# Two transformer layers, then two hybrid convolution and attention layers, 256 tokens

A Trainium2 kernel in Tile, and a series of changes to it. Each change is traced through the code, then its result is given.

The kernel runs 256 tokens of width 1024 through an attention layer, a retention layer, their gated feed-forward blocks and two hybrid layers. Weights stream through SBUF as high and low parts (`whi`, `wlo`), `gemm_col` and `gemm_k` accumulate products in eight PSUM banks, and the scalar and vector engines run the epilogues. Each epilogue or attention unit is a Python generator on a heap keyed by estimated PE time, so a `yield` with a delay decides where its next matmuls and transposes fall in the traced order. The PE is under `tc.manual_schedule` and keeps that order. The framework tracks every tile access, sets the semaphores between engines, and passes a tag's slot on only after all accessors of the earlier tile.

## The inputs

The reference program's inputs, by name, type and shape:

~~~text
x: float32 [1, 256, 1024]
c: float32 [1, 1024]
ada_w: float32 [2, 1024, 6144]
ada_b: float32 [2, 6144]
norm_gains: float32 [2, 2, 1024]
att_w_qkv: float32 [1, 1024, 3072]
att_w_o: float32 [1, 1024, 1024]
ret_w_in: float32 [1, 1024, 6144]
ret_gn: float32 [1, 2048]
ret_w_o: float32 [1, 2048, 1024]
ffn_w_gate_up: float32 [2, 1024, 5632]
ffn_w_down: float32 [2, 2816, 1024]
final_norm: float32 [1024]
norm_g_2: float32 [2, 1024]
w_in_2: float32 [2, 1024, 11168]
b_gate_2: float32 [2, 3072]
conv_w_2: float32 [2, 3, 512]
conv_b_2: float32 [2, 512]
q_a_norm_g_2: float32 [2, 256]
w_uq_2: float32 [2, 256, 768]
kv_a_norm_g_2: float32 [2, 128]
w_ukv_2: float32 [2, 128, 1024]
mla_q_norm_g_2: float32 [2, 96]
mla_k_norm_g_2: float32 [2, 96]
dil_q_norm_g_2: float32 [2, 3, 64]
dil_k_norm_g_2: float32 [2, 3, 64]
w_out_a_2: float32 [2, 512, 1024]
w_out_b_2: float32 [2, 512, 1024]
w_out_c_2: float32 [2, 512, 1024]
w_o_2: float32 [2, 1024, 1024]
~~~

## The kernel

This version passes the check below. Parts that the changes do not touch are left out, as marked.

~~~python
import heapq
import math
from contextlib import ExitStack
import numpy as np
import concourse.bass as bass
import concourse.tile as tile
from concourse import mybir
F32 = mybir.dt.float32
F32R = mybir.dt.float32r
AF = mybir.ActivationFunctionType
ALU = mybir.AluOpType
AX = mybir.AxisListType
PS = bass.MemoryType.PSUM
D = 1024
S = 256
DFF = 2816
NIN = 11168
NEG = -1e30
BIG = 1e30
RAW, WB = 2, 8
AT0, DSM, DAT, GT = 8, 2, 2, 2
C1, C2 = 2, 3
R_L0, R_FFN, R_L1 = 2, 0.56, 0.66
PRI = 150
# ... lines 25 to 27 left out
D_DQ, D_SOFTD, D_Z, D_MERGE = 7.82, 6.65, 10.24, 2.46
SP_SB, SP_MB, SP_MLA, SP_DIL = 2.6, 2.6, 13.0, 4.5
def _r(a, b):
    return list(range(a, b))
QKV0 = [_r(0, 512) + _r(1024, 1536)]
QKV_BLOCKS = [_r(2048, 2560), _r(512, 1024), _r(1536, 2048), _r(2560, 3072)]
RET_BLOCKS = [_r(i * 512, i * 512 + 512) for i in range(12)]
FFN_BLOCKS = [_r(i * 256, i * 256 + 256) + _r(DFF + i * 256, DFF + i * 256 + 256) for i in range(11)]
IN_BLOCKS = [_r(2048, 2464)]
# ... lines 37 to 43 left out
B_CONV, B_GA, B_DIL, B_ZB, B_GB, B_ZC, B_GC = 1, 5, 7, 19, 20, 22, 23
UQ_BLOCKS = [_r(0, 768)]
UKV_BLOCKS = [[h * 128 + j for h in range(8) for j in range(64)]
# ... lines 47 to 60 left out
def pack(W, blocks):
    K = W.shape[0]
# ... lines 63 to 68 left out
FULL = [_r(0, 1024)]
C_QA, C_KVA, C_CW, C_CB, C_DQ, C_DK, NCOL = 0, 2, 3, 15, 19, 22, 25
def col(v):
    return v.reshape(-1, 128).T
# ... lines 73 to 111 left out
def constants():
    f = np.float32
    o = {}
    i = np.arange(128)
    diag = np.where(i[None, :] <= i[:, None], 0.0, NEG)
    o["k_causal"] = np.concatenate([diag, np.zeros((128, 128)), diag], axis=1).astype(f)
    st = (i[:, None] < i[None, :]) * 1.0
    o["k_strict"] = np.concatenate([st, st], axis=1).astype(f)
    o["k_sq"] = np.concatenate([np.eye(128), np.where(i[:, None] >= i[None, :], -1.0, 0.0),
                                -np.ones((128, 128)), np.ones((128, 128))], axis=1).astype(f)
    def rope(d):
        inv = f(10000.0) ** (-np.arange(0, d, 2, dtype=f) / f(d))
        ang = np.arange(S, dtype=f)[:, None] * inv[None, :].astype(f)
        c, s = np.cos(ang), np.sin(ang)
        t = np.stack([c, s, -s], axis=1).astype(f)
        return np.ascontiguousarray(t.reshape(2, 128, 3, d // 2).transpose(1, 0, 2, 3).reshape(128, -1))
    o["k_rope64"] = rope(64)
    o["k_rope256"] = rope(256)
    o["k_rope32"] = rope(32)
    dec = np.zeros((128, 4, 384))
    for h in range(4):
        lg = math.log(1.0 - 2.0 ** (-5.0 - h))
        d = i[None, :] - i[:, None]
        dg = np.where(d >= 0, np.exp(lg * np.maximum(d, 0)), 0.0) / 16.0
        cr = np.exp(lg * (128 + d)) / 16.0
        dec[:, h] = np.concatenate([dg, cr, dg], axis=1)
    o["k_decay"] = dec.reshape(128, -1).astype(f)
    n = 24
    m = 2.0 ** (-8.0 * np.arange(1, n + 1) / n).reshape(3, 8)
    dist = (i[:, None] + 128 - np.arange(256)[None, :])
    tab = np.zeros((8, 128, 3, 256))
    for gi, dl in enumerate((1, 4, 16)):
        ok = (dist >= 0) & (dist % dl == 0) & (dist // dl <= 128)
        for h in range(8):
            tab[h, :, gi] = np.where(ok, -m[gi, h] * dist * 8.0, NEG)
    o["k_dil"] = tab.reshape(8, 128, 768).astype(f)
    return o
def plan_weights():
    out = []
    def add(key, K, blocks):
        for lst in chunks_of(K, blocks):
            out.extend((key, s) for s in lst)
    add("w_qkv0", D, QKV0)
    add("w_qkv", D, QKV_BLOCKS)
    add("w_ao", D, FULL)
    add("w_gu0", D, FFN_BLOCKS)
    add("w_dn0", DFF, FULL)
    add("w_ret", D, RET_BLOCKS)
    add("w_ro", 2048, FULL)
    add("w_gu1", D, FFN_BLOCKS)
    add("w_dn1", DFF, FULL)
    for l in range(2):
        ch = chunks_of(D, IN_BLOCKS)
        def blk(a, b):
            for lst in ch[a:b]:
                out.extend((f"w_in{l}", s) for s in lst)
        blk(0, 2)
        blk(2, C1)
        add(f"w_uq{l}", 256, UQ_BLOCKS)
        blk(C1, C2)
        add(f"w_ukv{l}", 128, UKV_BLOCKS)
        blk(C2, B_GA + 2)
        add(f"w_out_a{l}", 512, FULL)
        blk(B_DIL, B_GB + 2)
        add(f"w_out_b{l}", 512, FULL)
        blk(B_ZC, B_GC + 2)
        add(f"w_out_c{l}", 512, FULL)
        add(f"w_o{l}", D, FULL)
    return out
def pieces_of(spec):
    step = max(1, 1024 // spec[3])
    return [(k, min(step, spec[2] - k)) for k in range(0, spec[2], step)]
def us32(n):
    return max(0.214, n * 0.00168)
class Job:
    def __init__(self, gen):
        self.gen, self.done = gen, False
class Kern:
    def __init__(self, tc, ctx, a):
        self.tc, self.nc, self.a, self.ctx = tc, tc.nc, a, ctx
        nc = tc.nc
        self.T, self.V, self.A, self.G = nc.tensor, nc.vector, nc.scalar, nc.gpsimd
        self.base = ctx.enter_context(tc.tile_pool(name="base", bufs=1))
        self.wp = ctx.enter_context(tc.tile_pool(name="wp", bufs=WB))
        self.hp = ctx.enter_context(tc.tile_pool(name="hp", bufs=1))
        self.wk = ctx.enter_context(tc.tile_pool(name="wk", bufs=2))
        self.pp = ctx.enter_context(tc.tile_pool(name="pp", bufs=8, space=PS))
        self.n = 0
        self.now, self.heap, self.inside = 0.0, [], False
        self.bg, self.rate, self.credit = [], 1.0, 0.0
        self.last_ada = None
        self.plan, self.emitted, self.taken, self.out, self.ready = plan_weights(), 0, 0, 0, {}
    def nm(self, s):
        self.n += 1
        return f"{s}_{self.n}"
    def bank(self):
        return self.pp.tile([128, 512], F32, tag="p", name=self.nm("p"))
    def pool(self, name):
        return self.tc.tile_pool(name=self.nm(name), bufs=1, reuse_waits="tile")
    def bcast(self, tl, src):
        self.nc.sync.dma_start(tl, src.partition_broadcast(128))
    def mm(self, out, lhsT, rhs, first=True, last=True, us=0.214, skip=False):
        self.now += us
        self.T.matmul(out, lhsT=lhsT, rhs=rhs, start=first, stop=last, skip_group_check=skip)
    def tr(self, out, in_):
        self.now += 0.109
        self.T.transpose(out, in_, self.ident)
    def push(self, job, d):
        self.n += 1
        heapq.heappush(self.heap, (self.now + d, self.n, job))
    def spawn(self, gen, delay=0.0):
        job = Job(gen)
        if delay > 0:
            self.push(job, delay)
        else:
            self.step(job)
        return job
    def step(self, job):
        was, self.inside = self.inside, True
        try:
            self.push(job, next(job.gen))
        except StopIteration:
            job.done = True
        self.inside = was
    def tick(self):
        if self.inside:
            return
        while self.heap and self.heap[0][0] <= self.now:
            self.step(heapq.heappop(self.heap)[2])
    def wait(self, *jobs):
        for job in jobs:
            while not job.done:
                due, _, j = heapq.heappop(self.heap)
                self.now = max(self.now, due)
                self.step(j)
    def raw(self, ap, L):
        r = self.wp.tile([128, 2048], F32, tag="raw", bufs=RAW, name=self.nm("raw"))
        self.nc.sync.dma_start(r[:, :L], ap)
        return r
    def flat(self, key, off, L):
        return self.a[key][off:off + 128 * L].rearrange("(p l) -> p l", p=128)
    def pump(self, limit=99):
        while self.emitted < len(self.plan) and limit > 0:
# ... lines 255 to 261 left out
            for k, m in ps:
                hi = self.wp.tile([128, 1024], F32R, tag="whi", name=self.nm("whi"))
                lo = self.wp.tile([128, 1024], F32R, tag="wlo", name=self.nm("wlo"))
# ... lines 265 to 284 left out
    def free(self, n=1):
        self.out -= n
        self.pump()
# ... lines 288 to 294 left out
    def mm3(self, ps, h, w, first, last, n):
# ... lines 296 to 301 left out
        self.tick()
    def gemm_col(self, h, key, chunks, epi, b0=0, sub=None, group=1):
        jobs = []
        for g0 in range(0, len(chunks), group):
            blocks = []
            for bi in range(g0, min(g0 + group, len(chunks))):
                lst = chunks[bi]
                blocks.append((bi, lst[0][3], lst[-1][1] + lst[-1][2],
                               [p for s in lst for p in self.take(key, s)]))
            group = 1 if group > 1 and g0 + group >= group else group
            for t in range(2):
                for bi, n, kt, ws in blocks:
                    subs = sub or [(0, n)]
                    for si, (s0, s1) in enumerate(subs):
                        ps = self.bank()
                        for k0, nk, wh, wl in ws:
                            for k in range(k0, k0 + nk):
                                self.mm3(ps[:, :s1 - s0], h(k, t),
                                         (wh[:, k - k0, s0:s1], wl[:, k - k0, s0:s1]), k == 0, k == kt - 1, s1 - s0)
                            if t == 1 and si == len(subs) - 1:
                                self.free()
                        jobs.append(self.spawn(epi(b0 + bi, t, s0, ps[:, :s1 - s0])))
                        self.tick()
        return jobs
# ... lines 326 to 328 left out
        def go(w, t):
            k0, nk, wh, wl = w
            for k in range(k0, k0 + nk):
                for n in range(2):
                    sl = slice(n * 512, n * 512 + 512)
                    self.mm3(ps[t][n], h(k, t), (wh[:, k - k0, sl], wl[:, k - k0, sl]), k == 0, k == kt - 1, 512)
# ... lines 335 to 352 left out
    def rstd(self, ss, n, eps):
        self.V.tensor_scalar(ss, ss, eps, None, ALU.add)
        self.G.tensor_tensor(ss, ss, self.mh[:, :n], ALU.pow)
    def split(self, hi, lo, src, scale=None):
        if scale is None:
            self.A.copy(hi, src)
            self.V.tensor_tensor(lo, src, hi.bitcast(F32), ALU.subtract)
        else:
            self.A.activation(hi, src, AF.Copy, scale=scale)
            self.V.scalar_tensor_tensor(lo, src, scale, hi.bitcast(F32), ALU.mult, ALU.subtract)
    def trs(self, rows, m, w=128):
        pt = self.bank()
        for k in range(m):
            self.tr(pt[:, k * 128:k * 128 + 128], rows[:, k * 128:k * 128 + 128])
        return pt[:, :m * 128].rearrange("p (k n) -> p k n", n=128)
    def new_hT(self):
        hT = [(self.hp.tile([128, 8, 128], F32R, tag=f"hh{t}", name=self.nm("hh")),
               self.hp.tile([128, 8, 128], F32R, tag=f"hl{t}", name=self.nm("hl"))) for t in range(2)]
        return hT
    def mean_sq(self, t, both=False):
        ss = self.wk.tile([128, 2], F32, tag="ss", bufs=4, name=self.nm("ss"))
        junk = self.wk.tile([128, D], F32, tag="xn", name=self.nm("junk"))
        for n in range(2):
            sl = slice(n * 512, n * 512 + 512)
            if both and n:
                self.V.tensor_tensor_reduce(junk[:, sl], self.x[t][:, sl], self.x[t][:, sl], 1.0 / 1024, 0.0,
                                            ALU.mult, ALU.add, ss[:, n:n + 1])
                continue
            self.A.activation(junk[:, sl], self.x[t][:, sl], AF.Square, scale=1.0 / 32, accum_out=ss[:, n:n + 1])
        self.V.tensor_scalar(ss[:, 0:1], ss[:, 0:1], ss[:, 1:2], 1e-6, ALU.add, ALU.add)
        self.G.tensor_tensor(ss[:, 0:1], ss[:, 0:1], self.mh[:, 0:1], ALU.pow)
        return ss[:, 0:1], junk
# ... lines 385 to 397 left out
    def first(self):
        return self.tc.high_priority(offset=PRI)
    def h_of(self, hT, jobs):
        def h(k, t):
            self.wait(jobs[t])
            return hT[t][0][:, k], hT[t][1][:, k]
        return h
    def residual(self, t, ps, gate):
        for n in range(2):
# ... lines 407 to 410 left out
            tmp = self.wk.tile([128, 512], F32, tag="rtmp", name=self.nm("res"))
            self.V.tensor_tensor(tmp, ps[n], gate[:, sl], ALU.mult)
            self.V.tensor_tensor(self.x[t][:, sl], self.x[t][:, sl], tmp, ALU.add)
    def ada(self, pool, l, v):
        job = Job(None)
        self.bg.append(self.ada_steps(job, pool, l, v))
        return job
    def ada_steps(self, job, pool, l, v):
        acc = pool.tile([128, D], F32, tag="acc", bufs=1, name=self.nm("acc"))
        self.G.memset(acc, 0.0)
        self.nc.sync.dma_start(acc[0:1, :], self.a["ada_b"][l * 6 + v:l * 6 + v + 1, :])
        job.out = tl = pool.tile([128, D], F32, tag="ABGABF"[v], name=self.nm("bc"))
# ... lines 423 to 432 left out
        hi, lo = (pool.tile([128, D], F32R, tag=x, name=self.nm(x)) for x in ("acch", "accl"))
# ... lines 434 to 448 left out
    def finish(self, *jobs):
        for job in jobs:
            while job.gen is None:
                self.feed()
            self.wait(job)
        return [job.out for job in jobs]
    def rotary(self, out, src, tab, t, nh, half):
        V = self.V
        s4 = src.rearrange("p (h j d) -> p h j d", j=2, d=half)
        tmp = self.wk.tile([128, 512], F32, tag="rtmp", name=self.nm("rt"))
        t4 = tmp[:, :nh * 2 * half].rearrange("p (h j d) -> p h j d", j=2, d=half)
        cos = tab[:, t, 0, :][:, None, :].to_broadcast([128, 2 * nh, half])
        sin = tab[:, t, 1, :][:, None, :].to_broadcast([128, nh, half])
        nsin = tab[:, t, 2, :][:, None, :].to_broadcast([128, nh, half])
        V.tensor_tensor(out.rearrange("p (h d) -> p h d", d=half), src.rearrange("p (h d) -> p h d", d=half), cos, ALU.mult)
        V.tensor_tensor(t4[:, :, 0], s4[:, :, 1], nsin, ALU.mult)
        V.tensor_tensor(t4[:, :, 1], s4[:, :, 0], sin, ALU.mult)
        V.tensor_tensor(out, out, tmp[:, :nh * 2 * half], ALU.add)
    def causal_job(self, q, k, scale, aT):
        V, A = self.V, self.A
        qT, kT = q(), k()
        ps = self.bank()
        self.mm(ps[:, 0:128], qT[:, 0:128], kT[:, 0:128])
        self.mm(ps[:, 128:384], qT[:, 128:256], kT, us=0.432)
        sm = self.ph.tile([128, 384], F32, tag="sm", bufs=self.smb, name=self.nm("sm"))
        st = self.wk.tile([128, 6], F32, tag="st", bufs=8, name=self.nm("st"))
        halves = ((0, 128), (128, 384))
        for t, (c0, c1) in enumerate(halves):
            V.tensor_tensor_reduce(sm[:, c0:c1], ps[:, c0:c1], self.causal[:, c0:c1], 1.0, NEG, ALU.add, ALU.max,
                                   st[:, t:t + 1])
        V.tensor_scalar_mul(st[:, 2:4], st[:, 0:2], -scale)
        for t, (c0, c1) in enumerate(halves):
            A.activation(sm[:, c0:c1], sm[:, c0:c1], AF.Exp, bias=st[:, 2 + t:3 + t], scale=scale,
                         accum_out=st[:, 4 + t:5 + t])
        V.reciprocal(st[:, 4:6], st[:, 4:6])
        for t, (c0, c1) in enumerate(halves):
            A.activation(sm[:, c0:c1], sm[:, c0:c1], AF.Copy, scale=st[:, 4 + t:5 + t])
        yield D_SOFT if self.smb != 2 else D_SOFTM
        A.copy(aT, self.trs(sm, 3))
    def av_pair(self, v, h0, aTs):
        pv = self.bank()
        for j in range(2):
            c = (h0 + j) * 64
            self.mm(pv[64 * j:64 * j + 64, 0:256], v[:, 0, c:c + 64], aTs[j][:, 0:2, :], True, False, 0.25, True)
        for j in range(2):
            c = (h0 + j) * 64
            self.mm(pv[64 * j:64 * j + 64, 128:256], v[:, 1, c:c + 64], aTs[j][:, 2, :], False, True, 0.15, True)
        return pv[:, 0:256]
    def sb_job(self, q, k, aT):
        V, A = self.V, self.A
        qT, kT = q(), k()
        ps = self.bank()
        self.mm(ps[:, 0:256], kT[:, 0:128], qT, True, True, 0.432, True)
        self.mm(ps[:, 256:384], kT[:, 128:256], qT[:, 128:256], False, True, 0.216, True)
        e = self.ph.tile([128, 384], F32, tag="sbe", bufs=3, name=self.nm("sbe"))
        sp = self.ph.tile([128, 384], F32, tag="sm", bufs=self.smb, name=self.nm("sbs"))
        A.activation(e, ps[:, :384], AF.Abs)
        A.activation(e, e, AF.Exp, scale=-1.0)
        A.activation(e, e, AF.Ln, bias=1.0)
        V.scalar_tensor_tensor(sp, ps[:, :384], 0.0, e, ALU.max, ALU.add)
        d2 = lambda x: x.rearrange("p (j n) -> p j n", n=128)[:, 0:3:2]
        V.tensor_tensor(d2(sp), d2(sp), self.strict, ALU.mult)
        yield D_SB
        self.mm(ps[:, 0:256], self.ntri, sp[:, 0:256], False, True, 0.432, True)
        self.mm(ps[:, 128:256], self.nones, sp[:, 256:384], False, True, 0.216, True)
        self.mm(ps[:, 256:384], self.ntri, sp[:, 256:384], False, True, 0.216, True)
        A.activation(aT, ps[:, :384].rearrange("p (j n) -> p j n", n=128), AF.Exp)
        V.scalar_tensor_tensor(aT[:, 0:3:2], aT[:, 0:3:2], BIG, self.strict, ALU.min, ALU.mult)
        yield 2.5
    def startup(self, p):
        nc, V, A = self.nc, self.V, self.A
        b, a = self.base, self.a
        self.x = [b.tile([128, D], F32, name=f"x{t}") for t in range(2)]
        cc = b.tile([128, 8], F32, name="cc")
        nc.scalar.dma_start(cc, a["c"])
        self.ident = b.tile([128, 128], F32, name="ident")
        nc.scalar.dma_start(self.ident, a["k_sq"][:, 0:128])
        sq = p.tile([128, 256], F32, name="sq")
        nc.scalar.dma_start(sq, a["k_sq"][:, 128:384])
        self.ntri, self.nones = sq[:, 0:128], sq[:, 128:256]
        self.ones = p.tile([128, 128], F32, name="ones")
        V.memset(self.ones, 1.0)
        self.ones_r = p.tile([128, 128], F32R, name="ones_r")
        V.tensor_copy(self.ones_r, self.ones)
        for t in range(2):
            nc.sync.dma_start(self.x[t], a["x"][t * 128:(t + 1) * 128])
        c0 = p.tile([128, 24], F32, name="cols0")
        nc.scalar.dma_start(c0, a["cols0"])
        self.cols = b.tile([128, 2 * NCOL], F32, name="cols")
        nc.scalar.dma_start(self.cols, a["cols"])
        self.mh = b.tile([128, 8], F32, name="mh")
        V.memset(self.mh, -0.5)
        cpad = p.tile([128, 8, 32], F32, tag="acch", name="cpad")
        V.memset(cpad, 0.0)
        th = b.tile([128, 8], F32, name="cth")
        A.activation(th, cc, AF.Tanh, scale=0.5)
        self.sc = b.tile([128, 8], F32, name="csc")
        V.scalar_tensor_tensor(self.sc, th, 1.0, cc, ALU.add, ALU.mult)
        V.tensor_scalar_mul(self.sc, self.sc, 0.5)
        V.tensor_copy(cpad[:, :, 0], self.sc)
        xT = [p.tile([128, 4, 256], F32, tag=n, name="xT" + n) for n in ("A", "B")]
        for t in range(2):
            r, xn = self.mean_sq(t, True)
            V.tensor_scalar_mul(xn, self.x[t], r)
            for n in range(2):
                A.copy(xT[n][:, :, t * 128:t * 128 + 128], self.trs(xn[:, n * 512:n * 512 + 512], 4))
        hT = self.new_hT()
        ss = {}
        def load(j):
            ss[j] = []
            for i in range(2):
                w = self.ph.tile([128, 4, 256], F32, tag=("k0", "q0", "k1", "q1")[j % 2 * 2 + i], name=self.nm("as"))
                nc.sync.dma_start(w, self.flat("ada_s", j * 128 * 2048, 2048)[:, i * 1024:i * 1024 + 1024]
                                  .rearrange("p (k n) -> p k n", k=4))
                ss[j].append(w)
        def part_a(j):
            w = ss.pop(j)
            ps = self.bank()
            for k in range(8):
                q = 32 * (k % 4)
                self.mm(ps[q:q + 32, 0:256], cpad[:, k], w[k // 4][:, k % 4], k < 4, k >= 4, 0.15)
            rs = self.wk.tile([128, 512], F32, tag="rows", bufs=4, name=self.nm("rs"))
            A.copy(rs[:, 0:256], ps[:, 0:256])
            return rs
        def part_c(j, rs):
            ps = self.bank()
            for i in range(2):
                self.mm(ps[:, i:i + 1], rs[:, i * 128:i * 128 + 128], self.ones[:, 0:1], us=0.245)
            m = self.wk.tile([128, 2], F32, tag="ss", bufs=4, name=self.nm("mod"))
            V.tensor_tensor(m[:, 0:1], ps[:, 0:1], c0[:, j:j + 1], ALU.add)
            V.tensor_scalar(m[:, 1:2], ps[:, 1:2], c0[:, 8 + j:9 + j], 1.0, ALU.add, ALU.add)
            V.tensor_tensor(m[:, 1:2], m[:, 1:2], c0[:, 16 + j:17 + j], ALU.mult)
            src = xT[j // 4][:, j % 4]
            f = self.wk.tile([128, 256], F32, tag="rtmp", name=self.nm("hf"))
# ... lines 583 to 592 left out
        def part_g(j, t):
            k0, _, wh, wl = ws[j]
            for n in range(2):
                sl = slice(n * 512, n * 512 + 512)
                self.mm3(ps[t][n], (hT[t][0][:, j], hT[t][1][:, j]), (wh[:, j - k0, sl], wl[:, j - k0, sl]),
                         j == 0, j == 7, 512)
# ... lines 599 to 616 left out
    def layer0(self, lp):
        nc, V, A = self.nc, self.V, self.A
        with self.pool("l0") as p:
# ... lines 620 to 624 left out
            rope = p.tile([128, 2, 3, 32], F32, name="rope64")
            nc.sync.dma_start(rope, self.a["k_rope64"].rearrange("p (t j d) -> p t j d", t=2, j=3))
            self.causal = p.tile([128, 384], F32, name="causal0")
            nc.sync.dma_start(self.causal, self.a["k_causal"])
            self.strict = p.tile([128, 2, 128], F32, name="strict")
            nc.sync.dma_start(self.strict, self.a["k_strict"].rearrange("p (j n) -> p j n", j=2))
            h = lambda k, t: (hT[t][0][:, k], hT[t][1][:, k])
            qT = [p.tile([128, 4, 256], F32, tag=f"q{j}", name=f"qT{j}") for j in range(2)]
            kT = [p.tile([128, 4, 256], F32, tag=f"k{j}", name=f"kT{j}") for j in range(2)]
            v = [p.tile([128, 2, 512], F32, name=f"v{j}") for j in range(2)]
            oT, aTs, sj, avj = [None, None], {}, {}, {}
            def qk0(t, w):
                rows = self.wk.tile([128, 512], F32, tag="rows", bufs=4, name=self.nm("rows"))
# ... lines 638 to 646 left out
            def epi(b, t, _, ps):
                if b in (0, 3):
                    A.copy(v[b // 3][:, t], ps)
                    return
                rows = self.wk.tile([128, 512], F32, tag="rows", bufs=4, name=self.nm("rows"))
                self.rotary(rows, ps, rope, t, 8, 32)
                yield D_ROT0
                A.copy((qT if b == 1 else kT)[1][:, :, t * 128:t * 128 + 128], self.trs(rows, 4))
            def score(hd, deps):
# ... lines 656 to 659 left out
                aTs[hd] = aT = p.tile([128, 3, 128], F32, tag="aT", bufs=AT0, name=self.nm("aT"))
                q, k = (lambda: qT[j][o:o + 64, pr]), (lambda: kT[j][o:o + 64, pr])
                yield from self.sb_job(q, k, aT) if j == 0 else self.causal_job(q, k, 0.125, aT)
            def av(pr, deps):
# ... lines 664 to 667 left out
                if oT[j] is None:
                    oT[j] = [p.tile([128, 4, 256], F32R, tag=f"{x}{j}", name=f"oT{x}{j}") for x in "qk"]
# ... lines 670 to 684 left out
            def ho(k, t):
                self.wait(avj[k])
                return tuple(x[:, k % 4, t * 128:t * 128 + 128] for x in oT[k // 4])
# ... lines 688 to 709 left out
        def epi(t, ps):
            obj.jobs[t] = self.spawn(chain(t, ps))
            return
            yield
        def h(k, t):
            self.wait(obj.jobs[t])
            return obj.hT[t][0][:, k], obj.hT[t][1][:, k]
        obj.epi, obj.h = epi, h
        return obj
    def ffn(self, lp, l, h, nxt, jobs):
        V, A = self.V, self.A
        self.rate = R_FFN
        with self.pool(f"ffn{l}") as p:
            self.ph = p
            act = [(p.tile([128, 22, 128], F32R, name=f"ah{t}"), p.tile([128, 22, 128], F32R, name=f"al{t}"))
                   for t in range(2)]
            done = {}
            def epi(b, t, _, ps):
                th = p.tile([128, 256], F32, tag="fth", bufs=4, name=self.nm("fth"))
                A.activation(th, ps[:, 0:256], AF.Tanh, scale=0.5)
                V.scalar_tensor_tensor(th, th, 1.0, ps[:, 0:256], ALU.add, ALU.mult)
                V.tensor_tensor(th, th, ps[:, 256:512], ALU.mult)
                yield (D_FFN, D_FFN1)[l]
                self.split(act[t][0][:, 2 * b:2 * b + 2], act[t][1][:, 2 * b:2 * b + 2], self.trs(th, 2), scale=0.5)
# ... lines 734 to 740 left out
            def ha(k, t):
                self.wait(done[k // 2, t])
                return act[t][0][:, k], act[t][1][:, k]
# ... lines 744 to 746 left out
    def layer1(self, lp, h):
        nc, V, A = self.nc, self.V, self.A
        with self.pool("l1") as p:
            rope = p.tile([128, 2, 3, 128], F32, name="rope256")
            nc.sync.dma_start(rope, self.a["k_rope256"].rearrange("p (t j d) -> p t j d", t=2, j=3))
            dec = p.tile([128, 4, 384], F32, tag="dg", name="decay")
# ... lines 753 to 755 left out
            s4 = lambda dt=F32: p.tile([128, 4, 256], dt, tag="s4", bufs=9, name=self.nm("s4"))
# ... lines 757 to 760 left out
            def qk(b, t, _, ps):
                rows = self.wk.tile([128, 512], F32, tag="rows", bufs=4, name=self.nm("rows"))
# ... lines 763 to 770 left out
            def score(hd):
# ... lines 772 to 779 left out
                aT[hd] = p.tile([128, 384], F32, tag="raT", bufs=4, name=self.nm("raT"))
                V.tensor_tensor(aT[hd], ps[:, :384], dec[:, hd], ALU.mult)
                yield 1.5
            def head(hd, deps):
# ... lines 784 to 786 left out
                if hd % 2 == 0:
                    gn[0] = p.tile([128, D], F32, tag="dg", name=self.nm("gn"))
                    self.bcast(gn[0], self.a["rows"][7 + hd // 2])
                on[hd] = as_rows(s4())
                for t in range(2):
                    po = self.bank()
                    self.mm(po, aT[hd][:, t * 128:t * 128 + 128], v[hd][:, 0], True, t == 0, 0.86)
                    if t == 1:
                        self.mm(po, aT[hd][:, 256:384], v[hd][:, 1], False, True, 0.86)
                    st = self.wk.tile([128, 8], F32, tag="bn", bufs=4, name=self.nm("bn"))
                    V.bn_stats(st[:, 0:6], po)
                    V.bn_aggr(st[:, 6:8], st[:, 0:6])
                    self.rstd(st[:, 7:8], 1, 1e-5)
                    V.tensor_scalar(on[hd][:, t], po, st[:, 6:7], st[:, 7:8], ALU.subtract, ALU.mult)
                    V.tensor_tensor(on[hd][:, t], on[hd][:, t], gn[0][:, (hd % 2) * 512:(hd % 2) * 512 + 512], ALU.mult)
                    yield 2.0
            def vv(b, t, _, ps):
                if t == 0:
                    v[b - 4] = as_rows(s4())
                A.copy(v[b - 4][:, t], ps)
                return
                yield
# ... lines 809 to 813 left out
            def gg(b, t, _, ps):
                hd = b - 8
                th = self.wk.tile([128, 512], F32, tag="rows", bufs=4, name=self.nm("gth"))
# ... lines 817 to 821 left out
                yield D_GG
                if oT[hd] is None:
                    oT[hd] = (s4(F32R), s4(F32R))
                sl = slice(t * 128, t * 128 + 128)
                self.split(oT[hd][0][:, :, sl], oT[hd][1][:, :, sl], self.trs(th, 4), scale=0.5)
            jb = self.gemm_col(h, "w_ret", ch[8:12], gg, 8)
            gate, = self.finish(jobs[0])
            def ho(k, t):
                self.wait(jb[k // 4 * 2 + t])
                return tuple(x[:, k % 4, t * 128:t * 128 + 128] for x in oT[k // 4])
            nxt = self.res_norm(gate, lambda: self.finish(jobs[1], jobs[2])[::-1])
            self.gemm_k(ho, "w_ro", 16, nxt.epi)
        return nxt
    def hybrid(self, l, h, last):
        V = self.V
        cb = l * NCOL
        self.cv = lambda c: self.cols[:, cb + c:cb + c + 1]
        self.l, self.chs, self.key, self.h = l, chunks_of(D, IN_BLOCKS), f"w_in{l}", h
        with self.pool(f"h{l}") as p:
            gqk = p.tile([128, 3], F32, name="gqk")
            V.tensor_tensor(gqk, self.cols[:, cb + C_DQ:cb + C_DQ + 3], self.cols[:, cb + C_DK:cb + C_DK + 3], ALU.mult)
            obT = p.tile([128, 4, 256], F32, name="obT")
            merged = [p.tile([128, D], F32, name=f"mg{t}") for t in range(2)]
            with self.pool(f"mla{l}") as q:
                self.ph = q
                self.first_half(q, obT, merged)
            with self.pool(f"late{l}") as q:
                self.ph = q
                ocT = q.tile([128, 4, 256], F32, name="ocT")
                dj = self.dilated(q, gqk, ocT)
                mj = None
                for i, (b, oT) in enumerate(((B_ZB, obT), (B_ZC, ocT))):
                    zT = q.tile([128, 4, 256], F32, tag="zT", name=self.nm("zT"))
                    def ze(b, t, _, ps):
                        r = self.silu2(ps)
                        yield D_Z
                        self.A.activation(zT[:, :, t * 128:t * 128 + 128], self.trs(r, 4), AF.Copy, scale=0.5)
                    zj = self.gemm_col(h, self.key, self.chs[b:b + 1], ze, b)
                    def prep(oT=oT, zT=zT, zj=zj, deps=dj if i else []):
                        while not all(d.done for d in zj + deps):
                            yield 0.7
                        V.tensor_tensor(oT, oT, zT, ALU.mult)
                        yield 1.0
                    mj = self.branch(q, i + 1, oT, merged, self.spawn(prep(), 0.5))
                nxt = self.res_norm(None, None if last else lambda: (self.gain_row(l + 1, q, "gt", GT), None))
                self.gemm_k(lambda k, t: (self.wait(mj[t]), self.mT[t][0][:, k], self.mT[t][1][:, k])[1:], f"w_o{l}", 8, nxt.epi)
        return nxt
    def gain_row(self, l, pool, tag, bufs):
        g = pool.tile([128, D], F32, tag=tag, bufs=bufs, name=self.nm("gbn"))
        self.bcast(g, self.a["rows"][5 + l])
        return g
    def silu2(self, ps):
        r = self.wk.tile([128, 512], F32, tag="rows", bufs=4, name=self.nm("z"))
        self.A.activation(r, ps, AF.Tanh, scale=0.5)
        self.V.scalar_tensor_tensor(r, r, 1.0, ps, ALU.add, ALU.mult)
        return r
    def branch(self, q, i, yv, merged, ready):
# ... lines 879 to 881 left out
        gt = [q.tile([128, D], F32, tag="gt", bufs=GT, name=self.nm("gt")) for _ in range(2)]
        bg = q.tile([128, D], F32, tag="bg", name=self.nm("bg"))
        self.bcast(bg, self.a["rows"][9 + 3 * l + i])
        def ysplit():
            while not ready.done:
                yield 0.7
            y.extend(q.tile([128, 4, 256], F32R, tag=n, name=self.nm(n)) for n in ("yh", "yl"))
            self.split(y[0], y[1], yv)
# ... lines 890 to 913 left out
        def mix(t, ps):
            jobs[t] = self.spawn(chain(t, ps))
            return
            yield
        def hy(k, t):
            self.wait(yj)
            return tuple(x[:, k, t * 128:t * 128 + 128] for x in y)
        self.gemm_k(hy, f"w_out_{'abc'[i]}{l}", 4, mix)
        return jobs
    def first_half(self, p, obT, merged):
# ... lines 924 to 926 left out
        rope = p.tile([128, 2, 3, 16], F32, name="rope32")
        nc.sync.dma_start(rope, self.a["k_rope32"].rearrange("p (t j d) -> p t j d", t=2, j=3))
        self.causal = p.tile([128, 384], F32, name="causal")
        nc.sync.dma_start(self.causal, self.a["k_causal"])
        gq = p.tile([128, 2, 96], F32, name="gq")
        for j in range(2):
            self.bcast(gq[:, j], self.a["mlag"][2 * j + l])
        gc = p.tile([96, 4], F32, name="gc")
# ... lines 935 to 938 left out
        cTh = p.tile([128, 3, 256], F32R, tag="yh", name="cTh")
        cTl = p.tile([128, 3, 256], F32R, tag="yl", name="cTl")
        kpe = p.tile([128, 2, 32], F32, name="kpe")
        spe = p.tile([128, 2], F32, name="spe")
        qT = p.tile([96, 8, 256], F32, name="mqT")
        kT = p.tile([96, 8, 256], F32, name="mkT")
        vr = p.tile([128, 2, 512], F32, name="mv")
        uT = p.tile([128, 4, 256], F32, name="uT")
        sT = p.tile([128, 4, 256], F32, name="sT")
        y = p.tile([128, 4, 256], F32, name="yconv")
        hold = {}
        def conv(b, t, _, ps):
            i = b - B_CONV
            if i == 0:
                hold[t] = wk.tile([128, 512], F32, tag="rows", bufs=4, name=self.nm("ac"))
                A.copy(hold[t], ps)
                return
            if i == 2:
                hold[t] = r = wk.tile([128, 512], F32, tag="rows", bufs=4, name=self.nm("az"))
# ... lines 958 to 965 left out
        def b0(b, t, s0, ps):
# ... lines 967 to 969 left out
            sq = wk.tile([128, 512], F32, tag="rtmp", name=self.nm("csq"))
            ss = wk.tile([128, 8], F32, tag="dss", bufs=4, name=self.nm("css"))
            rows = wk.tile([128, 512], F32, tag="rows", bufs=4, name=self.nm("crows"))
# ... lines 973 to 987 left out
        def cT(k, t):
            self.wait(cj[2 * t])
            return cTh[:, k, t * 128:t * 128 + 128], cTl[:, k, t * 128:t * 128 + 128]
# ... lines 991 to 997 left out
        def rope_in(x, t, nh):
            tmp = wk.tile([128, 2, 8, 32], F32, tag="rtmp", name=self.nm("rp"))
# ... lines 1000 to 1006 left out
        qr = [p.tile([128, 8, 96], F32, tag="qr", bufs=2, name=f"qr{t}") for t in range(2)]
        def qe(b, t, s0, ps):
            h0 = s0 // 96
            sq = wk.tile([128, 512], F32, tag="rtmp", name=self.nm("qsq"))
            ss = wk.tile([128, 8], F32, tag="dss", bufs=4, name=self.nm("qss"))
# ... lines 1012 to 1024 left out
        def ke(b, t, s0, ps):
# ... lines 1026 to 1028 left out
            sq = wk.tile([128, 512], F32, tag="rtmp", name=self.nm("ksq"))
            ss = wk.tile([128, 8], F32, tag="dss", bufs=4, name=self.nm("kss"))
# ... lines 1031 to 1037 left out
            kr = p.tile([128, 8, 96], F32, tag="qr", bufs=2, name=self.nm("kr"))
            kn = kr[:, :, 0:64]
            V.tensor_tensor(kn, ps.rearrange("p (h d) -> p h d", d=64), r3.to_broadcast([128, 8, 64]), ALU.mult)
            kp = p.tile([128, 1, 32], F32, tag="kp", bufs=2, name=self.nm("kp"))
# ... lines 1042 to 1049 left out
        def pair(pr, deps):
# ... lines 1051 to 1054 left out
            for j in range(2):
                hd = 2 * pr + j
                aTs.append(p.tile([128, 3, 128], F32, tag="maT", bufs=4, name=self.nm("maT")))
                yield from self.causal_job(lambda: qT[:, hd], lambda: kT[:, hd], 96.0 ** -0.5, aTs[j])
            yield 1.5
            A.copy(obT[:, pr], self.av_pair(vr, 2 * pr, aTs))
        prev = []
        for pr in range(4):
            prev = prev + [self.spawn(pair(pr, aj), 2.0 + SP_MLA * pr)]
        uj += self.gemm_col(self.h, self.key, self.chs[C2:B_GA], conv, C2)
        def taps():
            while not all(j.done for j in uj):
                yield 0.7
            for k in range(4):
                w = lambda tap: cv(C_CW + tap * 4 + k)
                V.tensor_scalar(y[:, k], uT[:, k], w(2), cv(C_CB + k), ALU.mult, ALU.add)
                V.scalar_tensor_tensor(y[:, k, 1:256], uT[:, k, 0:255], w(1), y[:, k, 1:256], ALU.mult, ALU.add)
# ... lines 1072 to 1075 left out
    def dilated(self, q, gqk, ocT):
        V, A, wk = self.V, self.A, self.wk
        pj = []
        for pr in range(4):
            dq, dk = (q.tile([128, 3, 256], F32, tag=n, bufs=2, name=self.nm(n)) for n in ("dq", "dk"))
            dv = q.tile([128, 2, 384], F32, tag="dv", bufs=2, name=self.nm("dv"))
            b0 = B_DIL + 3 * pr
            def epi(b, t, _, ps, b0=b0, dq=dq, dk=dk, dv=dv):
                if b - b0 == 2:
                    A.copy(dv[:, t], ps)
                    return
                sq = wk.tile([128, 512], F32, tag="rtmp", name=self.nm("dsq"))
                ss = wk.tile([128, 8], F32, tag="dss", bufs=4, name=self.nm("dss"))
                rows = wk.tile([128, 512], F32, tag="rows", bufs=4, name=self.nm("rows"))
                A.activation(sq[:, :384], ps, AF.Square, scale=0.125)
                V.tensor_reduce(ss[:, :6], sq[:, :384].rearrange("p (h d) -> p h d", d=64), AX.X, ALU.add)
                self.rstd(ss[:, :6], 6, 1e-6)
                V.tensor_tensor(rows[:, :384].rearrange("p (h d) -> p h d", d=64), ps.rearrange("p (h d) -> p h d", d=64),
                                ss[:, :6, None].to_broadcast([128, 6, 64]), ALU.mult)
                yield D_DQ
                src = self.trs(rows, 3)
                sl = slice(t * 128, t * 128 + 128)
                if b == b0:
                    A.copy(dq[:, :, sl], src)
                else:
                    V.tensor_tensor(dk[:, :, sl], src, gqk[:, :, None].to_broadcast([128, 3, 128]), ALU.mult)
            jb = self.gemm_col(self.h, self.key, self.chs[b0:b0 + 3], epi, b0)
            pj.append(self.spawn(self.dil_pair(pr, dq, dk, dv, ocT, jb), 0.5))
        return pj
    def dil_pair(self, pr, dq, dk, dv, ocT, deps):
        V, A = self.V, self.A
        pv = None
        tabs = []
        for j in range(2):
            tab = self.ph.tile([128, 3, 256], F32, tag="dtab", bufs=2, name=self.nm("dtab"))
            self.nc.sync.dma_start(tab, self.a["k_dil"][2 * pr + j].rearrange("p (g n) -> p g n", g=3))
            tabs.append(tab)
        while not all(d.done for d in deps):
            yield 0.7
        yield 1.0
        pend, res = [], {}
        for j in range(2):
            for t in range(2):
                pend.append(self.spawn(self.dil_unit(j * 64, t, dq, dk, tabs[j], res)))
                yield SP_DIL
        pv = self.bank()
        for j in range(2):
            for t in range(2):
                job = pend[2 * j + t]
                while not job.done:
                    yield 0.5
                aT, o, nb = res[64 * j, t], 64 * j, 3 * (t + 1)
                for i in range(nb):
                    g, k = i // (t + 1), i % (t + 1)
                    self.mm(pv[o:o + 64, t * 128:t * 128 + 128], dv[:, k, g * 128 + o:g * 128 + o + 64], aT[:, i],
                            t == 0 and i == 0, i == nb - 1, 0.14, True)
        A.copy(ocT[:, pr], pv[:, :256])
    def dil_unit(self, o, t, dq, dk, tab, res):
        V, A = self.V, self.A
        nk = (t + 1) * 128
        st = self.wk.tile([128, 6], F32, tag="st", bufs=8, name=self.nm("dst"))
        sm = self.ph.tile([128, 768], F32, tag="dsm", bufs=DSM, name=self.nm("dsm"))
        s3 = sm[:, :3 * nk].rearrange("p (g n) -> p g n", g=3)
        for bi, gs in enumerate([[0, 1, 2]] if t == 0 else [[0, 1], [2]]):
            ps = self.bank()
            for j, g in enumerate(gs):
                self.mm(ps[:, j * nk:(j + 1) * nk], dq[o:o + 64, g, t * 128:t * 128 + 128], dk[o:o + 64, g, 0:nk], us=us32(nk))
            w = len(gs)
            V.tensor_tensor_reduce(s3[:, gs[0]:gs[0] + w], ps[:, :w * nk].rearrange("p (g n) -> p g n", g=w),
                                   tab[:, gs[0]:gs[0] + w, 256 - nk:256], 1.0, NEG, ALU.add, ALU.max, st[:, bi:bi + 1])
        if t == 0:
            V.tensor_scalar_mul(st[:, 2:3], st[:, 0:1], -0.125)
        else:
            V.tensor_scalar(st[:, 2:3], st[:, 0:1], st[:, 1:2], -0.125, ALU.max, ALU.mult)
        e = sm[:, :3 * nk]
        A.activation(e, e, AF.Exp, bias=st[:, 2:3], scale=0.125, accum_out=st[:, 3:4])
        V.reciprocal(st[:, 3:4], st[:, 3:4])
        V.tensor_scalar_mul(e, e, st[:, 3:4])
        yield D_SOFTD
        aT = self.ph.tile([128, 6, 128], F32, tag="daT", bufs=DAT, name=self.nm("daT"))
        nb = 3 * (t + 1)
        for b0 in range(0, nb, 4):
            m = min(4, nb - b0)
            (A.copy if b0 == 0 else V.tensor_copy)(aT[:, b0:b0 + m], self.trs(e[:, b0 * 128:], m))
        res[o, t] = aT
        yield 1.5
def build(tc, a, stop=99):
    nc = tc.nc
    with ExitStack() as ctx:
        K = Kern(tc, ctx, a)
        ctx.enter_context(tc.manual_schedule(engines={mybir.EngineType.PE}))
        def done():
            for t in range(2):
                nc.sync.dma_start(a["out"][t * 128:(t + 1) * 128], K.x[t])
        with K.pool("ada") as lp:
            n = K.layer0(lp)
            if stop == 0:
                K.wait(*n.jobs)
                return done()
            j0 = [K.ada(lp, 0, 5), K.ada(lp, 1, 0), K.ada(lp, 1, 1)]
            n = K.ffn(lp, 0, n.h, lambda p: K.res_norm(K.finish(j0[0])[0], lambda: K.finish(*j0[1:])[::-1]), j0)
            if stop == 1:
                K.wait(*n.jobs)
                return done()
            n = K.layer1(lp, n.h)
            if stop == 2:
                K.wait(*n.jobs)
                return done()
            j1 = [K.ada(lp, 1, 5)]
            def last(p):
                fg = lp.tile([128, D], F32, tag="B", name="fg")
                K.bcast(fg, a["rows"][4])
                return K.res_norm(K.finish(j1[0])[0], lambda: (K.gain_row(0, lp, "A", 1), None), final=fg)
            n = K.ffn(lp, 1, n.h, last, j1)
            if stop <= 4:
                K.wait(*n.jobs)
                return done()
        for l in range(2):
            n = K.hybrid(l, n.h, l == 1)
            if stop == 5 + l:
                if l == 0:
                    K.wait(*n.jobs)
                return done()
        done()
def program(arrays, stop=99):
# ... lines 1201 to 1204 left out
    for n, v in arrays.items():
        a[n] = nc.dram_tensor(f"in_{n}_dram", v.shape, mybir.dt.from_np(v.dtype), kind="ExternalInput").ap()
    a["out"] = nc.dram_tensor("out_0_dram", (S, D), F32, kind="ExternalOutput").ap()
# ... lines 1208 to 1218 left out
~~~

## The check

Each version is built for the chip and then run in the instruction-level simulator with its race detector on. The run must end, and the outputs must be finite and agree with the reference within bounds. A version can fail by a data race (a PSUM bank conflict among them), a semaphore race, a deadlock, NaN or inf, wrong values, a read of memory that it has not written, or a refusal by the build. The simulator fills memory that was never written with NaN and refuses most reads of bytes that still belong to an earlier tile. Tile gives a tile its slot at its first write; tiles of one tag take their slots in the order in which the code first writes them, while other ready work may be reordered; a deadlock over slots is found when the kernel is built.

## Change 1, to the kernel above

~~~diff
--- before.py
+++ after.py
@@ -1150,7 +1150,7 @@
         e = sm[:, :3 * nk]
         A.activation(e, e, AF.Exp, bias=st[:, 2:3], scale=0.125, accum_out=st[:, 3:4])
         V.reciprocal(st[:, 3:4], st[:, 3:4])
-        V.tensor_scalar_mul(e, e, st[:, 3:4])
+        A.activation(e, e, AF.Copy, scale=st[:, 3:4])
         yield D_SOFTD
         aT = self.ph.tile([128, 6, 128], F32, tag="daT", bufs=DAT, name=self.nm("daT"))
         nb = 3 * (t + 1)
~~~

The change has the scalar engine, instead of the vector engine, multiply the exponentials in `dil_unit` by the reciprocal of their row sum. Two things are to be checked: whether the `A.activation` copy with `scale=st[:, 3:4]` reads the finished reciprocal and computes the same in-place product, and whether `e` is completely scaled before the `trs` calls read it and its `dsm` slot passes on.

`V.reciprocal(st[:, 3:4], st[:, 3:4])` writes the column that the new line passes as `scale`, and it reads the sum that the `Exp` wrote through `accum_out`. Each step crosses between the scalar and vector engines on a tracked tile, so semaphores order `Exp`, reciprocal and copy. The Trainium skill's page "ScalarE: Activation LUTs" gives an ACTIVATE as func(scale * in + bias), with a per-partition pointer allowed as scale. `AF.Copy` therefore yields each exponential times its row's reciprocal, in place, element for element.

`e` is `sm[:, :3 * nk]`: 384 columns for t = 0 and 768 for t = 1, covered by the one instruction. The transposes follow `yield D_SOFTD` in the same generator and read three blocks, or four and then two; the PE waits for the copy before reading them.

A `dsm` slot, one of `DSM` = 2, passes on after those transposes. The yields and the additions to `self.now` are untouched, so PE order and the order of first writes stay the same. One instruction changes engine; it takes no new slot and the work it waits for is traced before it, so no wait becomes circular.

Verdict: it passes the check.

Result: the version passed the check.

## Change 2, to the kernel above

~~~diff
--- before.py
+++ after.py
@@ -482,7 +482,7 @@
                          accum_out=st[:, 4 + t:5 + t])
         V.reciprocal(st[:, 4:6], st[:, 4:6])
         for t, (c0, c1) in enumerate(halves):
-            A.activation(sm[:, c0:c1], sm[:, c0:c1], AF.Copy, scale=st[:, 4 + t:5 + t])
+            V.tensor_scalar_mul(sm[:, c0:c1], sm[:, c0:c1], st[:, 4 + t:5 + t])
         yield D_SOFT if self.smb != 2 else D_SOFTM
         A.copy(aT, self.trs(sm, 3))
     def av_pair(self, v, h0, aTs):
~~~

The change has the vector engine, instead of the scalar engine, multiply both parts of `sm` in `causal_job` by the reciprocal row sums in `st`. Two things are to be checked: whether `V.tensor_scalar_mul` with the column `st[:, 4 + t:5 + t]` gives the same per-row product in place, and whether both parts of `sm` are scaled before `trs` reads them on the PE.

The `Exp` activations leave the row sums in `st[:, 4:5]` and `st[:, 5:6]`, and `V.reciprocal(st[:, 4:6], st[:, 4:6])` inverts both. The new line passes one of these fp32 columns as the scalar. The Trainium skill's page "VectorE: DVE Perf Modes" describes a [P, 1] operand as read per partition, so row p is multiplied by its own reciprocal. Input and output are the same columns of `sm`, so even when two ports stream the halves each element is read and written at its own address. The product equals that of the scalar engine's scaled copy.

The ranges in `halves` are 0:128 and 128:384, together the 384 columns that `self.trs(sm, 3)` transposes. Both products are traced before `yield D_SOFT if self.smb != 2 else D_SOFTM`, and the transposes after it. The tracked accesses make each product wait for the `Exp` and for the reciprocal, which is now on the same engine, and make the PE wait for both products.

No yield or `self.now` changes, so PE order and the slot order of `sm` and `st` are kept.

Verdict: it passes the check.

Result: the version passed the check.

## Change 3, on top of change 1

~~~diff
--- before.py
+++ after.py
@@ -138,13 +138,14 @@
     o["k_decay"] = dec.reshape(128, -1).astype(f)
     n = 24
     m = 2.0 ** (-8.0 * np.arange(1, n + 1) / n).reshape(3, 8)
-    dist = (i[:, None] + 128 - np.arange(256)[None, :])
-    tab = np.zeros((8, 128, 3, 256))
-    for gi, dl in enumerate((1, 4, 16)):
+    tab = np.zeros((8, 128, 5, 128))
+    for c, (gi, off) in enumerate(((0, -1), (0, 0), (1, 0), (2, 0), (0, 1))):
+        dl = (1, 4, 16)[gi]
+        dist = 2 * (i[:, None] - i[None, :]) + off
         ok = (dist >= 0) & (dist % dl == 0) & (dist // dl <= 128)
         for h in range(8):
-            tab[h, :, gi] = np.where(ok, -m[gi, h] * dist * 8.0, NEG)
-    o["k_dil"] = tab.reshape(8, 128, 768).astype(f)
+            tab[h, :, c] = np.where(ok, -m[gi, h] * dist * 8.0, NEG)
+    o["k_dil"] = tab.reshape(8, 128, 640).astype(f)
     return o
 def plan_weights():
     out = []
@@ -183,6 +184,7 @@
     return [(k, min(step, spec[2] - k)) for k in range(0, spec[2], step)]
 def us32(n):
     return max(0.214, n * 0.00168)
+DIL_COLS = [[(0, 1), (0, 0), (1, 0), (2, 0)], [(0, 1), (1, 1), (2, 1), (0, 0)]]
 class Job:
     def __init__(self, gen):
         self.gen, self.done = gen, False
@@ -1080,9 +1082,13 @@
             dq, dk = (q.tile([128, 3, 256], F32, tag=n, bufs=2, name=self.nm(n)) for n in ("dq", "dk"))
             dv = q.tile([128, 2, 384], F32, tag="dv", bufs=2, name=self.nm("dv"))
             b0 = B_DIL + 3 * pr
+            eo = lambda x, t: x.rearrange("p g (r t i) -> p g t r i", r=2, t=2)[:, :, t]
             def epi(b, t, _, ps, b0=b0, dq=dq, dk=dk, dv=dv):
                 if b - b0 == 2:
-                    A.copy(dv[:, t], ps)
+                    nat = q.tile([128, 384], F32, tag="dvn", bufs=2, name=self.nm("dvn"))
+                    A.copy(nat, ps)
+                    for r in range(2):
+                        self.nc.sync.dma_start(dv[64 * t:64 * t + 64, r], nat[r:128:2])
                     return
                 sq = wk.tile([128, 512], F32, tag="rtmp", name=self.nm("dsq"))
                 ss = wk.tile([128, 8], F32, tag="dss", bufs=4, name=self.nm("dss"))
@@ -1103,12 +1109,10 @@
             pj.append(self.spawn(self.dil_pair(pr, dq, dk, dv, ocT, jb), 0.5))
         return pj
     def dil_pair(self, pr, dq, dk, dv, ocT, deps):
-        V, A = self.V, self.A
-        pv = None
         tabs = []
         for j in range(2):
-            tab = self.ph.tile([128, 3, 256], F32, tag="dtab", bufs=2, name=self.nm("dtab"))
-            self.nc.sync.dma_start(tab, self.a["k_dil"][2 * pr + j].rearrange("p (g n) -> p g n", g=3))
+            tab = self.ph.tile([128, 640], F32, tag="dtab", bufs=2, name=self.nm("dtab"))
+            self.nc.sync.dma_start(tab, self.a["k_dil"][2 * pr + j])
             tabs.append(tab)
         while not all(d.done for d in deps):
             yield 0.7
@@ -1124,39 +1128,27 @@
                 job = pend[2 * j + t]
                 while not job.done:
                     yield 0.5
-                aT, o, nb = res[64 * j, t], 64 * j, 3 * (t + 1)
-                for i in range(nb):
-                    g, k = i // (t + 1), i % (t + 1)
+                aT, o = res[64 * j, t], 64 * j
+                for i, (g, k) in enumerate(DIL_COLS[t]):
                     self.mm(pv[o:o + 64, t * 128:t * 128 + 128], dv[:, k, g * 128 + o:g * 128 + o + 64], aT[:, i],
-                            t == 0 and i == 0, i == nb - 1, 0.14, True)
-        A.copy(ocT[:, pr], pv[:, :256])
+                            t == 0 and i == 0, i == 3, 0.14, True)
+        self.A.copy(ocT[:, pr].rearrange("p (n r) -> p r n", r=2), pv[:, :256].rearrange("p (r n) -> p r n", r=2))
     def dil_unit(self, o, t, dq, dk, tab, res):
         V, A = self.V, self.A
-        nk = (t + 1) * 128
         st = self.wk.tile([128, 6], F32, tag="st", bufs=8, name=self.nm("dst"))
-        sm = self.ph.tile([128, 768], F32, tag="dsm", bufs=DSM, name=self.nm("dsm"))
-        s3 = sm[:, :3 * nk].rearrange("p (g n) -> p g n", g=3)
-        for bi, gs in enumerate([[0, 1, 2]] if t == 0 else [[0, 1], [2]]):
-            ps = self.bank()
-            for j, g in enumerate(gs):
-                self.mm(ps[:, j * nk:(j + 1) * nk], dq[o:o + 64, g, t * 128:t * 128 + 128], dk[o:o + 64, g, 0:nk], us=us32(nk))
-            w = len(gs)
-            V.tensor_tensor_reduce(s3[:, gs[0]:gs[0] + w], ps[:, :w * nk].rearrange("p (g n) -> p g n", g=w),
-                                   tab[:, gs[0]:gs[0] + w, 256 - nk:256], 1.0, NEG, ALU.add, ALU.max, st[:, bi:bi + 1])
-        if t == 0:
-            V.tensor_scalar_mul(st[:, 2:3], st[:, 0:1], -0.125)
-        else:
-            V.tensor_scalar(st[:, 2:3], st[:, 0:1], st[:, 1:2], -0.125, ALU.max, ALU.mult)
-        e = sm[:, :3 * nk]
-        A.activation(e, e, AF.Exp, bias=st[:, 2:3], scale=0.125, accum_out=st[:, 3:4])
+        sm = self.ph.tile([128, 512], F32, tag="dsm", bufs=DSM, name=self.nm("dsm"))
+        ps = self.bank()
+        for i, (g, k) in enumerate(DIL_COLS[t]):
+            self.mm(ps[:, i * 128:i * 128 + 128], dq[o:o + 64, g, t * 128:t * 128 + 128],
+                    dk[o:o + 64, g, k * 128:k * 128 + 128], us=0.218)
+        V.tensor_tensor_reduce(sm, ps, tab[:, t * 128:t * 128 + 512], 1.0, NEG, ALU.add, ALU.max, st[:, 0:1])
+        V.tensor_scalar_mul(st[:, 2:3], st[:, 0:1], -0.125)
+        A.activation(sm, sm, AF.Exp, bias=st[:, 2:3], scale=0.125, accum_out=st[:, 3:4])
         V.reciprocal(st[:, 3:4], st[:, 3:4])
-        A.activation(e, e, AF.Copy, scale=st[:, 3:4])
+        A.activation(sm, sm, AF.Copy, scale=st[:, 3:4])
         yield D_SOFTD
-        aT = self.ph.tile([128, 6, 128], F32, tag="daT", bufs=DAT, name=self.nm("daT"))
-        nb = 3 * (t + 1)
-        for b0 in range(0, nb, 4):
-            m = min(4, nb - b0)
-            (A.copy if b0 == 0 else V.tensor_copy)(aT[:, b0:b0 + m], self.trs(e[:, b0 * 128:], m))
+        aT = self.ph.tile([128, 4, 128], F32, tag="daT", bufs=DAT, name=self.nm("daT"))
+        A.copy(aT, self.trs(sm, 4))
         res[o, t] = aT
         yield 1.5
 def build(tc, a, stop=99):
~~~

The change recasts dilated attention over even and odd positions, with a five-block `k_dil`, four score blocks per unit from `DIL_COLS`, a DMA-filled `dv` and an interleaving copy into `ocT`. Two things are to be checked: whether the columns `epi` writes into `dq` and `dk` follow the position order that `k_dil` and `dv` use, and whether `tab[:, t * 128:t * 128 + 512]` matches `DIL_COLS[t]` block by block.

The two DMAs give partition 64t + i of `dv` block r the row 128t + 2i + r, so partition p of block k is position 2p + k. The table uses the same order: `dist = 2 * (i[:, None] - i[None, :]) + off` takes queries and keys at 2i or 2i + 1. The last copy likewise sends column 128r + n of `pv` to position 2n + r. But `epi` writes both `dq[:, :, sl]` and `dk[:, :, sl]` with `sl = slice(t * 128, t * 128 + 128)`, so column c holds position c.

In unit t = 0, column 1 of `dq` is query 1, yet it is biased and stored as position 2. Its first block reads `dk` columns 128 to 255. At row 1, column 0 the table allows distance 1, so the score of query 1 with key 128 weights the value of position 1.

For t = 0, `tab` blocks 0 to 3 have groups 0, 0, 1, 2 and offsets -1, 0, 0, 0, matching `DIL_COLS[0]`. For t = 1, blocks 1 to 4 match (0, 1), (1, 1), (2, 1), (0, 0). The misordered columns alone put wrong values into `ocT`.

Verdict: it gives wrong values.

Result: the version gave wrong values.

~~~text
output 0 (1, 256, 1024): relative error 3.640e-01 (under 2e-2 is asked for); farthest at (0, 252, 168): -178.69398498535156 for -277.59033203125
~~~
